# A change to a kernel

A Trainium2 kernel in Tile. Each change is traced through the code before it is run; then its result is given, and at the end why.

## The inputs

From the reference program:

~~~python
D_MODEL = 1024
BATCH = 1
SEQ = 512
DEPTH = 1
NORM_EPS = 1e-6
CHUNK = 128
N_BRANCHES = 2
GMLP_WIDTH = D_MODEL
GMLP_GROUPS = 8
GMLP_GROUP_DIM = GMLP_WIDTH // GMLP_GROUPS
SSM_EXPAND = 2
D_INNER = SSM_EXPAND * D_MODEL
HEAD_DIM = 64
N_SSM_HEADS = D_INNER // HEAD_DIM
N_SSM_GROUPS = 8
HEADS_PER_GROUP = N_SSM_HEADS // N_SSM_GROUPS
D_STATE = 128
CONV_WIDTH = 4
CONV_DIM = D_INNER + 2 * N_SSM_GROUPS * D_STATE
SSM_NORM_GROUP = D_INNER // N_SSM_GROUPS
D_FF = 4 * D_MODEL
IN_PROJ_DIM = 2 * GMLP_WIDTH + D_INNER + CONV_DIM + N_SSM_HEADS + N_BRANCHES * D_MODEL
_SPLITS = tuple(np.cumsum([2 * GMLP_WIDTH, D_INNER, CONV_DIM, N_SSM_HEADS]).tolist())
kernel_name = "hybrid_gmlp_ssd_gated_block"
_first_inputs = setup_inputs
_narrow_inputs = setup_inputs
~~~

The reference program's inputs, by name, type and shape:

~~~text
x: float32 [1, 512, 1024]
norm_mix_g: float32 [1, 1024]
w_in: float32 [1, 1024, 10272]
conv_w: float32 [1, 4, 1, 4096]
conv_b: float32 [1, 4096]
dt_bias: float32 [1, 32]
a_log: float32 [1, 32]
d_skip: float32 [1, 32]
ssm_norm_g: float32 [1, 2048]
v_norm_g: float32 [1, 1024]
v_norm_b: float32 [1, 1024]
w_spatial: float32 [1, 8, 128, 128]
b_spatial: float32 [1, 8, 128]
b_gates: float32 [1, 2048]
w_proj_a: float32 [1, 1024, 1024]
w_proj_b: float32 [1, 2048, 1024]
w_out: float32 [1, 1024, 1024]
norm_mlp_g: float32 [1, 1024]
w_mlp_up: float32 [1, 1024, 4096]
w_mlp_down: float32 [1, 4096, 1024]
norm_final_g: float32 [1024]
~~~

## The kernel

This version passes the check below.

~~~python
import heapq
from contextlib import ExitStack
import numpy as np
import concourse.bass as bass
import concourse.tile as tile
from concourse import mybir
from concourse._compat import with_exitstack
F32 = mybir.dt.float32
F32R = mybir.dt.float32r
AF = mybir.ActivationFunctionType
ALU = mybir.AluOpType
PSUM = bass.MemoryType.PSUM
DRAM = bass.MemoryType.DRAM
P = 128
T = 512
NT = T // P
DM = 1024
KD = DM // P
NH = 32
NG = 8
R = NH // NG
HD = 64
DFF = 4096
EPS = 1e-6
SA, SI, SB, SC = 8, 7, 8, 8
N2D = 10
WARM = 2, 0
PV_CONVW, PV_CONVB, PV_BG, PV_SSMG = 0, 128, 160, 176
PV_N = 192
SL = 1024
@with_exitstack
def block_kernel(ctx: ExitStack, tc: tile.TileContext, x, w_all, wspt, pvec, hvec, g_mix, g_mlp, g_fin, v_g, v_b,
                 b_sp, out):
    nc = tc.nc
    def pool(name, bufs=1, **kw):
        return tc.tile_pool(name=name, bufs=bufs, reuse_waits="tile", **kw)
    const = ctx.enter_context(pool("const"))
    wpool = ctx.enter_context(pool("wpool"))
    ps = ctx.enter_context(pool("ps", space=PSUM))
    dram = ctx.enter_context(pool("dram", space=DRAM))
    small = ctx.enter_context(pool("small"))
    dtp = ctx.enter_context(pool("dtp"))
    big = ctx.enter_context(pool("big"))
    ctx.enter_context(tc.manual_schedule(engines={mybir.EngineType.PE}))
    def acc_tile():
        return ps.tile([P, T], F32, tag="acc", name="acc", bufs=4)
    def sm_tile():
        return ps.tile([P, T], F32, tag="sm", name="sm", bufs=4)
    class Slabs:
        def __init__(self):
            self.ready, self.raws, self.loaded, self.made = [], [], 0, 0
            self.n = w_all.shape[0]
        def load(self):
            if self.loaded < self.n:
                raw = wpool.tile([P, SL], F32, tag="wraw", name="wraw", bufs=2)
                nc.sync.dma_start(raw, w_all[self.loaded])
                self.raws.append(raw)
                self.loaded += 1
        def make(self, lo_eng=None):
            if self.made == self.n:
                return
            if not self.raws:
                self.load()
            raw = self.raws.pop(0)
            hi = wpool.tile([P, SL], F32R, tag="whi", name="whi", bufs=4)
            lo = wpool.tile([P, SL], F32R, tag="wlo", name="wlo", bufs=4)
            nc.scalar.copy(hi, raw)
            (lo_eng or nc.vector).tensor_sub(lo, raw, hi.bitcast(F32))
            self.ready.append((hi, lo))
            self.made += 1
        def ahead(self, n):
            while len(self.ready) < n and self.made < self.n:
                self.make()
        def take(self, ahead=2):
            if not self.ready:
                self.make()
            s = self.ready.pop(0)
            self.ahead(ahead)
            return s
    slabs = Slabs()
    class Weave:
        def __init__(self):
            self.now, self.due, self.seq = 0.0, [], 0
        def at(self, delay, fn):
            heapq.heappush(self.due, (self.now + delay, self.seq, fn))
            self.seq += 1
        def step(self, d=1.0):
            self.now += d
            while self.due and self.due[0][0] <= self.now:
                heapq.heappop(self.due)[2]()
        def flush(self):
            while self.due:
                heapq.heappop(self.due)[2]()
    wv = Weave()
    def mm3(o, st, mv, first, last, d=1.0):
        nc.tensor.matmul(o, st[0], mv[1], start=first, stop=False)
        nc.tensor.matmul(o, st[1], mv[0], start=False, stop=False)
        nc.tensor.matmul(o, st[0], mv[0], start=False, stop=last)
        wv.step(d)
    def cut(pair, *idx):
        return tuple(a[(slice(None),) + idx] for a in pair)
    def wk(w, k, n=P):
        return cut(w, slice(k * n, (k + 1) * n))
    def tsl(t):
        return slice(t * P, (t + 1) * P)
    def tok_major(actT, evac, order="slabs"):
        accs = [acc_tile() for _ in range(NT)]
        def unit(t, kk, w):
            for j in range(2):
                k = 2 * kk + j
                mm3(accs[t], cut(actT, k, tsl(t)), wk(w, j, T), k == 0, k == KD - 1)
        if order == "slabs":
            for kk in range(4):
                w = slabs.take()
                for t in range(NT):
                    unit(t, kk, w)
                    if kk == 3:
                        evac(t, accs[t])
        else:
            w = slabs.take()
            for t in range(NT):
                unit(t, 0, w)
            ws = [slabs.take(0) for _ in range(3)]
            slabs.ahead(1)
            for t in range(NT):
                for kk in (1, 2, 3):
                    unit(t, kk, ws[kk - 1])
                evac(t, accs[t])
    def chan_major(actT, evac, n=1, ahead=2):
        for i in range(n):
            w = slabs.take(ahead)
            acc = acc_tile()
            for k in range(KD):
                mm3(acc, wk(w, k), cut(actT, k), k == 0, k == KD - 1)
            evac(i, acc)
    pv = const.tile([P, PV_N], F32, name="pv")
    hv = const.tile([P, 96], F32, name="hv")
    def rms_scale(ss):
        ms = small.tile([P, 1], F32, tag="rms_ms", name="rms_ms", bufs=4)
        nc.vector.tensor_scalar(ms, ss, 1.0 / DM, EPS, ALU.mult, ALU.add)
        rs = small.tile([P, 1], F32, tag="rms_rs", name="rms_rs", bufs=4)
        nc.gpsimd.tensor_tensor(rs, ms, mhalf[:, :1], ALU.pow)
        return rs
    def rms_norm(xt, gs, work):
        sq = work.tile([P, DM], F32, tag="rms_sq", name="rms_sq", bufs=1)
        ss = small.tile([P, 1], F32, tag="rms_ss", name="rms_ss", bufs=4)
        nc.scalar.activation(sq, xt, AF.Square, accum_out=ss)
        rs = rms_scale(ss)
        h = work.tile([P, DM], F32, tag="rms_h", name="rms_h", bufs=2)
        for b in range(2):
            hb = slice(b * T, (b + 1) * T)
            nc.vector.scalar_tensor_tensor(h[:, hb], xt[:, hb], rs, gs[b], ALU.mult, ALU.mult)
        return h
    def half_T(h, t, b, actT):
        pt = sm_tile()
        for j in range(4):
            nc.tensor.transpose(pt[:, tsl(j)], h[:, tsl(4 * b + j)], ident)
        ptv = pt.rearrange("p (j q) -> p j q", j=4)
        hi, lo = cut(actT, slice(4 * b, 4 * b + 4), tsl(t))
        nc.scalar.copy(hi, ptv)
        nc.vector.tensor_sub(lo, ptv, hi.bitcast(F32))
    def to_T(h, t, actT):
        for b in range(2):
            half_T(h, t, b, actT)
    ht_cm = pool("htp")
    htp = ht_cm.__enter__()
    hT = tuple(htp.tile([P, KD, T], F32R, name=n) for n in ("hTh", "hTl"))
    mA = big.tile([P, KD, T], F32, tag="big", name="mA")
    NC = NT * NH
    dt, ddt, ecs, cdec, cs = (dtp.tile([P, NT, NH], F32, name=n) for n in ("dt", "ddt", "ecs", "cdec", "cs"))
    csd = dram.tile([NT, NH, P], F32, name="csd")
    def flat(a):
        return a.rearrange("p t h -> p (t h)")
    ya_cm = pool("ya")
    yap = ya_cm.__enter__()
    yA = tuple(yap.tile([P, KD, T], F32R, name=n) for n in ("yah", "yal"))
    gm_cm = pool("gm")
    gm = gm_cm.__enter__()
    v = gm.tile([P, NT, DM], F32, name="v")
    ph0_cm = pool("ph0")
    ph0 = ph0_cm.__enter__()
    grow = ph0.tile([1, DM], F32, name="grow")
    xts = [ph0.tile([P, DM], F32, tag="xt", name="xt", bufs=4) for _ in range(NT)]
    halves = [slice(0, T), slice(T, DM)]
    with tc.manual_schedule():
        nc.scalar.dma_start(grow, g_mix[None, :])
        def load_x(t, parts=1):
            for b in range(parts):
                hb = slice(b * DM // parts, (b + 1) * DM // parts)
                nc.sync.dma_start(xts[t][:, hb], x[t * P:(t + 1) * P, hb])
        raws = [wpool.tile([P, SL], F32, tag="wraw", name="wraw", bufs=2) for _ in range(2)]
        load_x(0, 2)
        load_x(1)
        for i in range(2):
            for b in range(2):
                nc.sync.dma_start(raws[i][:, halves[b]], w_all[i, :, halves[b]])
        load_x(2)
        load_x(3)
        nc.sync.dma_start(hv, hvec.partition_broadcast(P))
        slabs.loaded = slabs.made = 2
        ones = const.tile([P, P], F32, name="ones")
        nc.gpsimd.memset(ones, 1.0)
        ident = const.tile([P, P], F32, name="ident")
        nc.gpsimd.affine_select(ident, ones, pattern=[[-1, P]], base=0, channel_multiplier=1,
                                compare_op=ALU.is_equal, fill=0.0)
        mhalf = const.tile([P, 4], F32, name="mhalf")
        nc.gpsimd.memset(mhalf, -0.5)
        triu = const.tile([P, P], F32, name="triu")
        nc.gpsimd.affine_select(triu, ones, pattern=[[1, P]], base=0, channel_multiplier=-1,
                                compare_op=ALU.is_ge, fill=0.0)
        warm = acc_tile()
        def keep_warm(n):
            for _ in range(n):
                nc.tensor.matmul(warm[:, :P], ident, ident, start=True, stop=True)
        keep_warm(WARM[0])
        gps = []
        for b in range(2):
            gp = sm_tile()
            nc.tensor.matmul(gp, ones[0:1, :], grow[:, halves[b]], start=True, stop=True)
            gps.append(gp)
        keep_warm(WARM[1])
        hs, rs = [], []
        sq = ph0.tile([P, DM], F32, tag="rms_sq", name="rms_sq", bufs=1)
        parts = [tuple(wpool.tile([P, SL], F32R, tag=n, name=n, bufs=4) for n in ("whi", "wlo")) for _ in range(2)]
        def square(t, n=1):
            ss = [small.tile([P, 1], F32, tag="rms_ss", name="rms_ss", bufs=4) for _ in range(n)]
            for b in range(n):
                hb = slice(b * DM // n, (b + 1) * DM // n)
                nc.scalar.activation(sq[:, hb], xts[t][:, hb], AF.Square, accum_out=ss[b])
            if n == 2:
                nc.vector.tensor_add(ss[0], ss[0], ss[1])
            rs.append(rms_scale(ss[0]))
        def gain(t):
            h = ph0.tile([P, DM], F32, tag="rms_h", name="rms_h", bufs=2)
            for b in range(2):
                nc.vector.scalar_tensor_tensor(h[:, halves[b]], xts[t][:, halves[b]], rs[t], gps[b], ALU.mult, ALU.mult)
            hs.append(h)
        def part(i, b, eng):
            if eng is None:
                nc.scalar.copy(parts[i][0][:, b], raws[i][:, b])
            else:
                eng.tensor_sub(parts[i][1][:, b], raws[i][:, b], parts[i][0][:, b].bitcast(F32))
        accs = [acc_tile() for _ in range(NT)]
        def vstep(t, k):
            w = cut(parts[k // 2], halves[k % 2])
            st = cut(hT, k, tsl(t))
            for i, (a, b) in enumerate(((0, 0), (1, 0), (0, 1))):
                nc.tensor.matmul(accs[t], st[a], w[b], start=k == 0 and i == 0, stop=False)
            wv.step()
        def hi_part(i, b):
            part(i, halves[b], None)
        def lo_part(i, b, eng):
            part(i, halves[b], eng)
        square(0, 2)
        gain(0)
        square(1)
        hi_part(0, 0)
        half_T(hs[0], 0, 0, hT)
        lo_part(0, 0, nc.gpsimd)
        hi_part(0, 1)
        half_T(hs[0], 0, 1, hT)
        lo_part(0, 1, nc.gpsimd)
        vstep(0, 0)
        vstep(0, 1)
        gain(1)
        for b in range(2):
            hi_part(1, b)
        lo_part(1, 0, nc.vector)
        lo_part(1, 1, nc.gpsimd)
        square(2)
        to_T(hs[1], 1, hT)
        vstep(0, 2)
        vstep(0, 3)
        gain(2)
        square(3)
        for k in range(2):
            vstep(1, k)
        to_T(hs[2], 2, hT)
        for k in range(2, 4):
            vstep(1, k)
        gain(3)
        for k in range(2):
            vstep(2, k)
        to_T(hs[3], 3, hT)
        for k in range(2, 4):
            vstep(2, k)
        slabs.make()
        slabs.make()
        for k in range(4):
            vstep(3, k)
    def vunit(t, kk, w):
        for j in range(2):
            k = 2 * kk + j
            mm3(accs[t], cut(hT, k, tsl(t)), wk(w, j, T), k == 0, k == KD - 1)
    for kk in (2, 3):
        w = slabs.take()
        for t in range(NT):
            vunit(t, kk, w)
            if kk == 3:
                nc.scalar.activation(v[:, t, 0:T], accs[t], AF.Gelu)
    ph0_cm.__exit__(None, None, None)
    nc.sync.dma_start(pv, pvec)
    dtw_cm = pool("dtw")
    dtw = dtw_cm.__enter__()
    xr = dtw.tile([P, NT, NH], F32, name="dt_x")
    da = dtw.tile([P, NT, NH], F32, name="dt_da")
    def dt_evac(_, acc):
        dtT = dtw.tile([NH, T], F32, name="dtT")
        nc.scalar.copy(dtT, acc[0:NH, :])
        def token_major():
            tp = sm_tile()
            for t in range(NT):
                nc.tensor.transpose(tp[:, t * NH:(t + 1) * NH], dtT[:, tsl(t)], ident[0:NH, 0:NH])
            nc.vector.tensor_tensor(xr, tp[:, :NC].rearrange("p (t h) -> p t h", t=NT),
                                    hv[:, None, 0:32].broadcast_to([P, NT, NH]), ALU.add)
            xf = flat(xr)
            ax, e, d, u, u2, q = (dtw.tile([P, NC], F32, name=f"dt_{i}") for i in range(6))
            nc.vector.scalar_tensor_tensor(ax, xf, -1.0, xf, ALU.mult, ALU.max)
            nc.scalar.activation(e, ax, AF.Exp, scale=-1.0)
            aexp = dtw.tile([P, NH], F32, name="dt_a")
            nc.scalar.activation(aexp, hv[:, 32:64], AF.Exp)
            nc.vector.tensor_scalar_add(d, e, 2.0)
            nc.vector.reciprocal(d, d)
            nc.vector.tensor_mul(u, e, d)
            nc.vector.tensor_mul(u2, u, u)
            nc.vector.tensor_scalar_mul(q, u2, 1.0 / 15.0)
            for m in (13, 11, 9, 7, 5, 3):
                nc.vector.scalar_tensor_tensor(q, q, 1.0 / m, u2, ALU.add, ALU.mult)
            nc.vector.scalar_tensor_tensor(q, q, 1.0, u, ALU.add, ALU.mult)
            nc.vector.tensor_scalar_max(xf, xf, 0.0)
            nc.vector.scalar_tensor_tensor(flat(dt), q, 2.0, xf, ALU.mult, ALU.add)
            nc.vector.tensor_tensor(da, dt, aexp[:, None, :].broadcast_to([P, NT, NH]), ALU.mult)
            nc.vector.tensor_scalar_mul(flat(da), flat(da), -1.0)
        def cumulate():
            cps = sm_tile()
            nc.tensor.matmul(cps[:, 0:NC], triu, flat(da), start=True, stop=True)
            nc.tensor.matmul(cps[:, NC:2 * NC], ones, flat(da), start=True, stop=True)
            nc.vector.tensor_copy(flat(cs), cps[:, 0:NC])
            nc.scalar.activation(flat(ecs), cps[:, 0:NC], AF.Exp)
            nc.scalar.activation(flat(cdec), cps[:, NC:2 * NC], AF.Exp)
            nc.vector.tensor_sub(flat(ddt), cps[:, NC:2 * NC], flat(cs))
            nc.scalar.activation(flat(ddt), flat(ddt), AF.Exp)
            nc.vector.tensor_mul(flat(ddt), flat(ddt), flat(dt))
        def store():
            tps = sm_tile()
            nc.tensor.transpose(tps[:, 0:P], flat(cs), ident)
            csT = dtw.tile([P, P], F32, name="csT")
            nc.vector.tensor_copy(csT, tps[:, 0:P])
            nc.sync.dma_start(csd.rearrange("t h l -> (t h) l"), csT)
        wv.at(4, token_major)
        wv.at(26, cumulate)
        wv.at(34, store)
    chan_major(hT, dt_evac)
    gm2_cm = pool("gm2")
    gm2 = gm2_cm.__enter__()
    wsp = gm2.tile([P, NG, P], F32, name="wsp")
    nc.sync.dma_start(wsp, wspt)
    nc.gpsimd.tensor_tensor(wsp, wsp, triu[:, None, :].broadcast_to([P, NG, P]), ALU.mult)
    bsp = gm2.tile([P, NG, P], F32, name="bsp")
    nc.sync.dma_start(bsp, b_sp.partition_broadcast(P))
    vgb = gm2.tile([P, DM], F32, name="vgb")
    nc.sync.dma_start(vgb, v_g.partition_broadcast(P))
    vbb = gm2.tile([P, DM], F32, name="vbb")
    nc.sync.dma_start(vbb, v_b.partition_broadcast(P))
    def v_evac(t, acc):
        nc.scalar.activation(v[:, t, T:2 * T], acc, AF.Gelu)
        st = small.tile([P, 2, 6], F32, tag="bnst", name="bnst", bufs=2)
        for i in range(2):
            nc.vector.bn_stats(st[:, i, :], v[:, t, i * T:(i + 1) * T])
        mv = small.tile([P, 2], F32, tag="bnmv", name="bnmv", bufs=2)
        nc.vector.bn_aggr(mv, st.rearrange("p a b -> p (a b)"))
        rs = small.tile([P, 1], F32, tag="bnrs", name="bnrs", bufs=2)
        nc.vector.tensor_scalar_add(mv[:, 1:2], mv[:, 1:2], EPS)
        nc.gpsimd.tensor_tensor(rs, mv[:, 1:2], mhalf[:, :1], ALU.pow)
        nc.vector.scalar_tensor_tensor(v[:, t, :], v[:, t, :], mv[:, 0:1], vgb, ALU.subtract, ALU.mult)
        nc.vector.scalar_tensor_tensor(v[:, t, :], v[:, t, :], rs, vbb, ALU.mult, ALU.add)
    tok_major(hT, v_evac)
    def ga_evac(n, acc):
        nc.scalar.activation(mA[:, n, :], acc, AF.Sigmoid, bias=pv[:, PV_BG + n:PV_BG + n + 1])
    chan_major(hT, ga_evac, KD)
    wv.flush()
    for g in range(NG):
        s = gm.tile([P, NT, P], F32, tag="s", name="s", bufs=2)
        def mix(g=g, s=s):
            sp = sm_tile()
            for t in range(NT):
                nc.tensor.matmul(sp[:, tsl(t)], v[:, t, tsl(g)], wsp[:, g, :], start=True, stop=True)
            nc.vector.tensor_tensor(s, sp.rearrange("p (t q) -> p t q", t=NT),
                                    bsp[:, g:g + 1, :].broadcast_to([P, NT, P]), ALU.add)
        def u_evac(_, acc, g=g, s=s):
            u = gm.tile([P, T], F32, tag="u", name="u", bufs=2)
            nc.scalar.activation(u, acc, AF.Gelu)
            sf = s.rearrange("p t q -> p (t q)")
            nc.vector.tensor_mul(sf, sf, u)
            nc.scalar.copy(yA[0][:, g, :], sf)
            nc.vector.tensor_sub(yA[1][:, g, :], sf, yA[0][:, g, :].bitcast(F32))
        wv.at(2, mix)
        chan_major(hT, u_evac)
    gm2_cm.__exit__(None, None, None)
    dtw_cm.__exit__(None, None, None)
    gm_cm.__exit__(None, None, None)
    def pa_evac(n, acc):
        nc.vector.tensor_mul(mA[:, n, :], acc, mA[:, n, :])
    chan_major(yA, pa_evac, KD)
    ya_cm.__exit__(None, None, None)
    ybp_cm = pool("ybp")
    ybp = ybp_cm.__enter__()
    yB = tuple(ybp.tile([P, KD, T], F32R, name=n) for n in ("yBh", "yBl"))
    pB = ybp.tile([P, KD, T], F32, name="pB")
    sd_cm = pool("ssd")
    sd = sd_cm.__enter__()
    zcur = {}
    def z_pair(gp):
        zs = sd.tile([P, NT, T], F32, tag="zs", name="zs", bufs=1)
        zcur[gp] = zs
        def z_evac(t, acc):
            nc.scalar.activation(zs[:, t, :], acc, AF.Silu)
        tok_major(hT, z_evac)
    def xbc(g):
        xc = sd.tile([P, 4, T], F32, tag="xc", name="xc", bufs=2)
        def conv(i, acc):
            ct = (2 * g, 2 * g + 1, 16 + g, 24 + g)[i]
            cw = pv[:, PV_CONVW + 4 * ct:PV_CONVW + 4 * ct + 4]
            cv = sd.tile([P, T], F32, tag="cv", name="cv", bufs=2)
            nc.scalar.activation(cv, acc, AF.Identity, scale=cw[:, 3:4], bias=pv[:, PV_CONVB + ct:PV_CONVB + ct + 1])
            for s_ in (1, 2, 3):
                nc.vector.scalar_tensor_tensor(cv[:, s_:], acc[:, :T - s_], cw[:, 3 - s_:4 - s_], cv[:, s_:],
                                               ALU.mult, ALU.add)
            nc.scalar.activation(xc[:, i, :], cv, AF.Silu)
        chan_major(hT, conv, 4)
        return xc
    def ssd(g, xc, last_delay=None):
        h0, h1 = R * g, R * (g + 1)
        st = {}
        def bc(a, c):
            return a[:, c, h0:h1].unsqueeze(2).broadcast_to([P, R, HD])
        def r4(a):
            return a.rearrange("p (r d) -> p r d", r=R)
        def stage_a(c):
            if c == 0:
                st["yg"] = sd.tile([P, NT, 256], F32, tag="yg", name="yg", bufs=2)
                st["ss"] = small.tile([P, NT], F32, tag="yss", name="yss", bufs=2)
            cl = tsl(c)
            csb = sd.tile([P, R, P], F32, tag="csb", name="csb", bufs=2)
            nc.sync.dma_start(csb, csd[c, h0:h1, :].partition_broadcast(P))
            sx = sm_tile()
            nc.tensor.matmul(sx[:, 3 * P:4 * P], xc[:, 2, cl], xc[:, 3, cl], start=True, stop=True)
            for i in range(3):
                nc.tensor.transpose(sx[:, tsl(i)], xc[:, i, cl], ident)
            lm = sd.tile([P, R, P], F32, tag="lm", name="lm", bufs=2)
            for r in range(R):
                nc.vector.tensor_scalar(lm[:, r, :], csb[:, r, :], cs[:, c, h0 + r:h0 + r + 1], 0.0,
                                        ALU.subtract, ALU.min)
            lmf = lm.rearrange("p r q -> p (r q)")
            nc.scalar.activation(lmf, lmf, AF.Exp)
            xb = sd.tile([P, 3 * P], F32, tag="xb", name="xb", bufs=2)
            nc.scalar.copy(xb, sx[:, 0:3 * P])
            xb4 = r4(xb[:, 0:256])
            cbm = sd.tile([P, P], F32, tag="cbm", name="cbm", bufs=2)
            nc.vector.tensor_mul(cbm, sx[:, 3 * P:4 * P], triu)
            nc.vector.tensor_tensor(lm, lm, cbm[:, None, :].broadcast_to([P, R, P]), ALU.mult)
            xdt = sd.tile([P, R, HD], F32, tag="xdt", name="xdt", bufs=2)
            nc.gpsimd.tensor_tensor(xdt, xb4, bc(dt, c), ALU.mult)
            if c < NT - 1:
                xdd = sd.tile([P, R, HD], F32, tag="xdd", name="xdd", bufs=2)
                nc.gpsimd.tensor_tensor(xdd, xb4, bc(ddt, c), ALU.mult)
            else:
                xdd = None
            xD = sd.tile([P, 256], F32, tag="xD", name="xD", bufs=2)
            nc.gpsimd.tensor_tensor(r4(xD), xb4, hv[:, 64 + h0:64 + h1].unsqueeze(2).broadcast_to([P, R, HD]), ALU.mult)
            st[c] = lm, xb, xdt, xdd, xD
        def stage_b(c):
            lm, xb, xdt, xdd, xD = st.pop(c)
            yp = sm_tile()
            hs = st.get("hs")
            if c < NT - 1:
                stp = sm_tile()
                nc.tensor.matmul(stp[:, 0:256], xb[:, 256:384], xdd.rearrange("p r d -> p (r d)"), start=True, stop=True)
                hn = sd.tile([P, 256], F32, tag="hs", name="hs", bufs=2)
                if c == 0:
                    nc.vector.tensor_copy(hn, stp[:, 0:256])
                else:
                    nc.vector.tensor_tensor(r4(hn), r4(hs), bc(cdec, c), ALU.mult)
                    nc.vector.tensor_add(hn, hn, stp[:, 0:256])
                st["hs"] = hn
            if c > 0:
                nc.tensor.matmul(yp[:, 256:512], xc[:, 3, tsl(c)], hs, start=True, stop=True)
            for r in range(R):
                nc.tensor.matmul(yp[:, r * HD:(r + 1) * HD], lm[:, r, :], xdt[:, r, :], start=True, stop=True)
            yv = st["yg"][:, c, :]
            if c > 0:
                nc.vector.tensor_tensor(r4(yv), r4(yp[:, 256:512]), bc(ecs, c), ALU.mult)
                nc.gpsimd.tensor_tensor(xD, xD, yv, ALU.add)
            nc.vector.tensor_add(yv, yp[:, 0:256], xD)
            nc.vector.tensor_mul(yv, yv, zcur[g // 2][:, c, (g % 2) * 256:(g % 2) * 256 + 256])
            sq = sd.tile([P, 256], F32, tag="ysq", name="ysq", bufs=1)
            nc.scalar.activation(sq, yv, AF.Square, accum_out=st["ss"][:, c:c + 1])
            if c == NT - 1:
                ss = st["ss"]
                rs = small.tile([P, NT], F32, tag="yrs", name="yrs", bufs=2)
                nc.vector.tensor_scalar(ss, ss, 1.0 / 256, EPS, ALU.mult, ALU.add)
                nc.gpsimd.tensor_tensor(rs, ss, mhalf, ALU.pow)
                for c_ in range(NT):
                    nc.vector.tensor_scalar_mul(st["yg"][:, c_, :], st["yg"][:, c_, :], rs[:, c_:c_ + 1])
        def stage_c(j):
            tp = sm_tile()
            for c in range(NT):
                nc.tensor.transpose(tp[:, tsl(c)], st["yg"][:, c, tsl(j)], ident)
            i = 2 * g + j
            sg = pv[:, PV_SSMG + i:PV_SSMG + i + 1]
            hi, lo = cut(yB, i % KD)
            nc.scalar.activation(hi, tp, AF.Copy, scale=sg)
            nc.vector.scalar_tensor_tensor(lo, tp, sg, hi.bitcast(F32), ALU.mult, ALU.subtract)
        for c in range(NT):
            wv.at(SA + SI * c, lambda c=c: stage_a(c))
            wv.at(SA + SI * c + SB, lambda c=c: stage_b(c))
        for j in range(2):
            wv.at(last_delay or SA + SI * 3 + SB + SC + j, lambda j=j: stage_c(j))
    def pb1_evac(n, acc):
        nc.scalar.copy(pB[:, n, :], acc)
    for g in range(NG):
        xc = xbc(g)
        if g % 2 == 0:
            z_pair(g // 2)
        ssd(g, xc, last_delay=KD * KD + 2 if g == 4 else None)
        if g == 4:
            chan_major(yB, pb1_evac, KD)
    def gb_evac(n, acc):
        sg = sd.tile([P, T], F32, tag="cv", name="sgb", bufs=2)
        nc.scalar.activation(sg, acc, AF.Sigmoid, bias=pv[:, PV_BG + KD + n:PV_BG + KD + n + 1])
        nc.vector.tensor_mul(pB[:, n, :], pB[:, n, :], sg)
        nc.vector.tensor_add(mA[:, n, :], mA[:, n, :], pB[:, n, :])
        nc.vector.tensor_copy(pB[:, n, :], sg)
    chan_major(hT, gb_evac, KD)
    wv.flush()
    sd_cm.__exit__(None, None, None)
    mg_cm = pool("mg", side="right")
    mg = mg_cm.__enter__()
    mg_t = tuple(mg.tile([P, KD, T], F32R, name=n) for n in ("mh", "ml"))
    def pb2_evac(n, acc):
        m = mg.tile([P, T], F32, tag="m", name="m", bufs=2)
        nc.vector.tensor_mul(m, acc, pB[:, n, :])
        nc.vector.tensor_add(m, m, mA[:, n, :])
        hi, lo = cut(mg_t, n)
        nc.scalar.copy(hi, m)
        nc.vector.tensor_sub(lo, m, hi.bitcast(F32))
    chan_major(yB, pb2_evac, KD)
    x1 = big.tile([P, NT, DM], F32, tag="big", name="x1")
    for t in range(NT):
        nc.sync.dma_start(x1[:, t, :], x[t * P:(t + 1) * P, :])
    def res_evac(nh):
        def evac(t, acc):
            xs = x1[:, t, nh * T:(nh + 1) * T]
            nc.vector.tensor_add(xs, acc, xs)
        return evac
    ybp_cm.__exit__(None, None, None)
    ht_cm.__exit__(None, None, None)
    tok_major(mg_t, res_evac(0))
    n2 = ctx.enter_context(pool("n2"))
    gbc = n2.tile([P, DM], F32, name="gbc2")
    nc.sync.dma_start(gbc, g_mlp.partition_broadcast(P))
    gfb = n2.tile([P, DM], F32, name="gfb")
    nc.sync.dma_start(gfb, g_fin.partition_broadcast(P))
    h2T = tuple(n2.tile([P, KD, T], F32R, name=n) for n in ("h2h", "h2l"))
    def n2_evac(t, acc):
        res_evac(1)(t, acc)
        h = rms_norm(x1[:, t, :], (gbc[:, 0:T], gbc[:, T:DM]), n2)
        wv.at(N2D, lambda: to_T(h, t, h2T))
    tok_major(mg_t, n2_evac, order="tokens")
    mg_cm.__exit__(None, None, None)
    mp_cm = pool("mlp")
    mp = mp_cm.__enter__()
    for qd in range(4):
        aT = tuple(mp.tile([P, KD, T], F32R, tag=n, name=n, bufs=1) for n in ("ah", "al"))
        def up_evac(n, acc):
            r_ = mp.tile([P, T], F32, tag="relu", name="relu", bufs=2)
            nc.scalar.activation(r_, acc, AF.Relu)
            nc.vector.tensor_mul(r_, r_, r_)
            hi, lo = cut(aT, n)
            nc.scalar.copy(hi, r_)
            nc.vector.tensor_sub(lo, r_, hi.bitcast(F32))
        if qd == 0:
            ws = [slabs.take(0) for _ in range(4)]
            accs = [acc_tile() for _ in range(4)]
            for hf in range(2):
                hc = slice(hf * 256, (hf + 1) * 256)
                for n in range(4):
                    for k in range(KD):
                        mm3(accs[n][:, hc], wk(ws[n], k), cut(h2T, k, hc), k == 0, k == KD - 1, d=0.5)
                    if hf == 1:
                        up_evac(n, accs[n])
                        slabs.ahead(min(n + 1, 2))
            chan_major(h2T, lambda i, acc: up_evac(4 + i, acc), 4)
        else:
            chan_major(h2T, up_evac, KD)
        if qd < 3:
            for nh in range(2):
                tok_major(aT, res_evac(nh))
    ss = [small.tile([P, 1], F32, tag="fss", name="fss", bufs=8) for _ in range(2 * NT)]
    def fin(nh):
        def evac(t, acc):
            res_evac(nh)(t, acc)
            xs = x1[:, t, nh * T:(nh + 1) * T]
            sq = n2.tile([P, DM], F32, tag="rms_sq", name="rms_sq", bufs=1)
            nc.scalar.activation(sq[:, 0:T], xs, AF.Square, accum_out=ss[2 * t + nh])
            if nh == 0:
                nc.vector.tensor_mul(xs, xs, gfb[:, 0:T])
                return
            nc.vector.tensor_add(ss[2 * t], ss[2 * t], ss[2 * t + 1])
            rs = rms_scale(ss[2 * t])
            o = n2.tile([P, DM], F32, tag="rms_h", name="rms_h", bufs=2)
            nc.scalar.activation(o[:, 0:T], x1[:, t, 0:T], AF.Copy, scale=rs)
            nc.sync.dma_start(out[t * P:(t + 1) * P, 0:T], o[:, 0:T])
            nc.vector.scalar_tensor_tensor(o[:, T:DM], xs, rs, gfb[:, T:DM], ALU.mult, ALU.mult)
            nc.sync.dma_start(out[t * P:(t + 1) * P, T:DM], o[:, T:DM])
        return evac
    tok_major(aT, fin(0))
    tok_major(aT, fin(1), order="tokens")
    mp_cm.__exit__(None, None, None)
def _stationary(w):
    k, n = w.shape
    return w.reshape(k // P, P, n // P, P).transpose(2, 1, 0, 3).reshape(n // P, P, k)
def _moving(w):
    k, n = w.shape
    return w.reshape(k // 256, 2, P, n // T, T).transpose(3, 0, 2, 1, 4).reshape(n // T, k // 256, P, SL)
def _layout(x, norm_mix_g, w_in, conv_w, conv_b, dt_bias, a_log, d_skip, ssm_norm_g, v_norm_g, v_norm_b,
            w_spatial, b_spatial, b_gates, w_proj_a, w_proj_b, w_out, norm_mlp_g, w_mlp_up, w_mlp_down, norm_final_g):
    w = w_in[0]
    uv, z, xbc, dt, gates = np.split(w, [2048, 4096, 8192, 8224], axis=1)
    mv = _moving(uv[:, 1024:])
    mz = _moving(z)
    xt = _stationary(xbc)
    gt = _stationary(gates)
    dtw = np.zeros((P, KD, P), dt.dtype)
    dtw[:, :, :NH] = dt.reshape(KD, P, NH).transpose(1, 0, 2)
    stream = [mv[0], dtw.reshape(1, P, SL), mv[1], gt[:8], _stationary(uv[:, :1024]), _stationary(w_proj_a[0])]
    for g in range(NG):
        stream.append(xt[[2 * g, 2 * g + 1, 16 + g, 24 + g]])
        if g % 2 == 0:
            stream.append(mz[g // 2])
        if g == 4:
            stream.append(_stationary(w_proj_b[0][:1024]))
    stream += [gt[8:], _stationary(w_proj_b[0][1024:])]
    mo = _moving(w_out[0])
    up = _stationary(w_mlp_up[0])
    stream += [mo[0], mo[1]]
    for qd in range(4):
        dn = _moving(w_mlp_down[0][1024 * qd:1024 * (qd + 1)])
        stream += [up[8 * qd:8 * qd + 8], dn[0], dn[1]]
    cw = conv_w[0, :, 0, :].reshape(4, 32, P).transpose(2, 1, 0).reshape(P, 128)
    pvec = np.concatenate([cw, conv_b[0].reshape(32, P).T, b_gates[0].reshape(16, P).T,
                           ssm_norm_g[0].reshape(16, P).T], axis=1)
    return {
        "x": x[0],
        "w_all": np.concatenate(stream, axis=0),
        "wspt": w_spatial[0].transpose(2, 0, 1),
        "pvec": pvec,
        "hvec": np.concatenate([dt_bias[0], a_log[0], d_skip[0]]),
        "g_mix": norm_mix_g[0], "g_mlp": norm_mlp_g[0], "g_fin": norm_final_g,
        "v_g": v_norm_g[0], "v_b": v_norm_b[0], "b_sp": b_spatial[0],
    }
def kernel(**inputs):
    import concourse.bacc as bacc
    from concourse.bass_utils import run_bass_kernel_spmd
    host = {k: np.ascontiguousarray(v) for k, v in _layout(**{k: np.asarray(v) for k, v in inputs.items()}).items()}
    nc = bacc.Bacc("TRN2", target_bir_lowering=False, num_devices=1)
    args = [nc.dram_tensor(f"in_{k}", a.shape, mybir.dt.from_np(a.dtype), kind="ExternalInput").ap()
            for k, a in host.items()]
    args.append(nc.dram_tensor("out_0", (T, DM), F32, kind="ExternalOutput").ap())
    with tile.TileContext(nc) as tc:
        block_kernel(tc, *args)
    r = run_bass_kernel_spmd(nc, [{f"in_{k}": a for k, a in host.items()}], core_ids=[0])
    return np.asarray(r.results[0]["out_0"]).reshape(1, T, DM)
~~~

## The check

Each version is built for the chip and then run in the instruction-level simulator with its race detector on. The run must end, and the outputs must be finite and agree with the reference within bounds. A version can fail by a data race, a semaphore race, a deadlock, NaN or inf, wrong values, a read of memory that it has not written, or a refusal by the build. The simulator fills memory that was never written with NaN and refuses most reads of bytes that still belong to an earlier tile. Tile gives a tile its slot at its first write; tiles of one tag take their slots in the order in which the code first writes them, while other ready work may be reordered; a deadlock over slots is found when the kernel is built.

## Change 1, to the kernel above

~~~diff
--- before.py
+++ after.py
@@ -28,8 +28,10 @@
 PV_CONVW, PV_CONVB, PV_BG, PV_SSMG = 0, 128, 160, 176
 PV_N = 192
 SL = 1024
+VW = 352
+NV = 12
 @with_exitstack
-def block_kernel(ctx: ExitStack, tc: tile.TileContext, x, w_all, wspt, pvec, hvec, g_mix, g_mlp, g_fin, v_g, v_b,
+def block_kernel(ctx: ExitStack, tc: tile.TileContext, x, w_v, w_all, wspt, pvec, hvec, g_mix, g_mlp, g_fin, v_g, v_b,
                  b_sp, out):
     nc = tc.nc
     def pool(name, bufs=1, **kw):
@@ -49,11 +51,15 @@
     class Slabs:
         def __init__(self):
             self.ready, self.raws, self.loaded, self.made = [], [], 0, 0
-            self.n = w_all.shape[0]
+            self.n = NV + w_all.shape[0]
         def load(self):
             if self.loaded < self.n:
                 raw = wpool.tile([P, SL], F32, tag="wraw", name="wraw", bufs=2)
-                nc.sync.dma_start(raw, w_all[self.loaded])
+                if self.loaded < NV:
+                    raw = raw[:, :2 * VW]
+                    nc.sync.dma_start(raw, w_v[self.loaded])
+                else:
+                    nc.sync.dma_start(raw, w_all[self.loaded - NV])
                 self.raws.append(raw)
                 self.loaded += 1
         def make(self, lo_eng=None):
@@ -62,8 +68,9 @@
             if not self.raws:
                 self.load()
             raw = self.raws.pop(0)
-            hi = wpool.tile([P, SL], F32R, tag="whi", name="whi", bufs=4)
-            lo = wpool.tile([P, SL], F32R, tag="wlo", name="wlo", bufs=4)
+            n = raw.shape[-1]
+            hi = wpool.tile([P, SL], F32R, tag="whi", name="whi", bufs=4)[:, :n]
+            lo = wpool.tile([P, SL], F32R, tag="wlo", name="wlo", bufs=4)[:, :n]
             nc.scalar.copy(hi, raw)
             (lo_eng or nc.vector).tensor_sub(lo, raw, hi.bitcast(F32))
             self.ready.append((hi, lo))
@@ -103,12 +110,12 @@
         return cut(w, slice(k * n, (k + 1) * n))
     def tsl(t):
         return slice(t * P, (t + 1) * P)
-    def tok_major(actT, evac, order="slabs"):
-        accs = [acc_tile() for _ in range(NT)]
+    def tok_major(actT, evac, order="slabs", n=T):
+        accs = [acc_tile()[:, :n] for _ in range(NT)]
         def unit(t, kk, w):
             for j in range(2):
                 k = 2 * kk + j
-                mm3(accs[t], cut(actT, k, tsl(t)), wk(w, j, T), k == 0, k == KD - 1)
+                mm3(accs[t], cut(actT, k, tsl(t)), wk(w, j, n), k == 0, k == KD - 1, n / T)
         if order == "slabs":
             for kk in range(4):
                 w = slabs.take()
@@ -167,7 +174,7 @@
     hT = tuple(htp.tile([P, KD, T], F32R, name=n) for n in ("hTh", "hTl"))
     mA = big.tile([P, KD, T], F32, tag="big", name="mA")
     NC = NT * NH
-    dt, ddt, ecs, cdec, cs = (dtp.tile([P, NT, NH], F32, name=n) for n in ("dt", "ddt", "ecs", "cdec", "cs"))
+    dt, ddt, ecs, cdec, ncs = (dtp.tile([P, NT, NH], F32, name=n) for n in ("dt", "ddt", "ecs", "cdec", "ncs"))
     csd = dram.tile([NT, NH, P], F32, name="csd")
     def flat(a):
         return a.rearrange("p t h -> p (t h)")
@@ -189,11 +196,12 @@
                 hb = slice(b * DM // parts, (b + 1) * DM // parts)
                 nc.sync.dma_start(xts[t][:, hb], x[t * P:(t + 1) * P, hb])
         raws = [wpool.tile([P, SL], F32, tag="wraw", name="wraw", bufs=2) for _ in range(2)]
+        vh = [slice(0, VW), slice(VW, 2 * VW)]
         load_x(0, 2)
         load_x(1)
         for i in range(2):
             for b in range(2):
-                nc.sync.dma_start(raws[i][:, halves[b]], w_all[i, :, halves[b]])
+                nc.sync.dma_start(raws[i][:, vh[b]], w_v[i, :, vh[b]])
         load_x(2)
         load_x(3)
         nc.sync.dma_start(hv, hvec.partition_broadcast(P))
@@ -240,17 +248,17 @@
                 nc.scalar.copy(parts[i][0][:, b], raws[i][:, b])
             else:
                 eng.tensor_sub(parts[i][1][:, b], raws[i][:, b], parts[i][0][:, b].bitcast(F32))
-        accs = [acc_tile() for _ in range(NT)]
+        accs = [acc_tile()[:, :VW] for _ in range(NT)]
         def vstep(t, k):
-            w = cut(parts[k // 2], halves[k % 2])
+            w = cut(parts[k // 2], vh[k % 2])
             st = cut(hT, k, tsl(t))
             for i, (a, b) in enumerate(((0, 0), (1, 0), (0, 1))):
                 nc.tensor.matmul(accs[t], st[a], w[b], start=k == 0 and i == 0, stop=False)
-            wv.step()
+            wv.step(VW / T)
         def hi_part(i, b):
-            part(i, halves[b], None)
+            part(i, vh[b], None)
         def lo_part(i, b, eng):
-            part(i, halves[b], eng)
+            part(i, vh[b], eng)
         square(0, 2)
         gain(0)
         square(1)
@@ -288,31 +296,24 @@
         slabs.make()
         for k in range(4):
             vstep(3, k)
-    def vunit(t, kk, w):
-        for j in range(2):
-            k = 2 * kk + j
-            mm3(accs[t], cut(hT, k, tsl(t)), wk(w, j, T), k == 0, k == KD - 1)
-    for kk in (2, 3):
-        w = slabs.take()
-        for t in range(NT):
-            vunit(t, kk, w)
-            if kk == 3:
-                nc.scalar.activation(v[:, t, 0:T], accs[t], AF.Gelu)
     ph0_cm.__exit__(None, None, None)
     nc.sync.dma_start(pv, pvec)
     dtw_cm = pool("dtw")
     dtw = dtw_cm.__enter__()
     xr = dtw.tile([P, NT, NH], F32, name="dt_x")
     da = dtw.tile([P, NT, NH], F32, name="dt_da")
-    def dt_evac(_, acc):
-        dtT = dtw.tile([NH, T], F32, name="dtT")
-        nc.scalar.copy(dtT, acc[0:NH, :])
-        def token_major():
-            tp = sm_tile()
-            for t in range(NT):
-                nc.tensor.transpose(tp[:, t * NH:(t + 1) * NH], dtT[:, tsl(t)], ident[0:NH, 0:NH])
-            nc.vector.tensor_tensor(xr, tp[:, :NC].rearrange("p (t h) -> p t h", t=NT),
-                                    hv[:, None, 0:32].broadcast_to([P, NT, NH]), ALU.add)
+    cs = dtw.tile([P, NT, NH], F32, name="cs")
+    for kk in (2, 3):
+        w = slabs.take()
+        for t in range(NT):
+            for j in range(2):
+                k = 2 * kk + j
+                mm3(accs[t], cut(hT, k, tsl(t)), wk(w, j, VW), k == 0, k == KD - 1, VW / T)
+            if kk == 3:
+                nc.scalar.activation(v[:, t, 0:VW - NH], accs[t][:, NH:VW], AF.Gelu)
+                nc.vector.tensor_add(xr[:, t, :], accs[t][:, 0:NH], hv[:, 0:NH])
+    def dt_side():
+        def softplus():
             xf = flat(xr)
             ax, e, d, u, u2, q = (dtw.tile([P, NC], F32, name=f"dt_{i}") for i in range(6))
             nc.vector.scalar_tensor_tensor(ax, xf, -1.0, xf, ALU.mult, ALU.max)
@@ -336,6 +337,7 @@
             nc.tensor.matmul(cps[:, 0:NC], triu, flat(da), start=True, stop=True)
             nc.tensor.matmul(cps[:, NC:2 * NC], ones, flat(da), start=True, stop=True)
             nc.vector.tensor_copy(flat(cs), cps[:, 0:NC])
+            nc.vector.tensor_scalar_mul(flat(ncs), flat(cs), -1.0)
             nc.scalar.activation(flat(ecs), cps[:, 0:NC], AF.Exp)
             nc.scalar.activation(flat(cdec), cps[:, NC:2 * NC], AF.Exp)
             nc.vector.tensor_sub(flat(ddt), cps[:, NC:2 * NC], flat(cs))
@@ -347,10 +349,10 @@
             csT = dtw.tile([P, P], F32, name="csT")
             nc.vector.tensor_copy(csT, tps[:, 0:P])
             nc.sync.dma_start(csd.rearrange("t h l -> (t h) l"), csT)
-        wv.at(4, token_major)
-        wv.at(26, cumulate)
-        wv.at(34, store)
-    chan_major(hT, dt_evac)
+        softplus()
+        wv.at(20, cumulate)
+        wv.at(28, store)
+    dt_side()
     gm2_cm = pool("gm2")
     gm2 = gm2_cm.__enter__()
     wsp = gm2.tile([P, NG, P], F32, name="wsp")
@@ -363,7 +365,7 @@
     vbb = gm2.tile([P, DM], F32, name="vbb")
     nc.sync.dma_start(vbb, v_b.partition_broadcast(P))
     def v_evac(t, acc):
-        nc.scalar.activation(v[:, t, T:2 * T], acc, AF.Gelu)
+        nc.scalar.activation(v[:, t, DM - VW:DM], acc, AF.Gelu)
         st = small.tile([P, 2, 6], F32, tag="bnst", name="bnst", bufs=2)
         for i in range(2):
             nc.vector.bn_stats(st[:, i, :], v[:, t, i * T:(i + 1) * T])
@@ -374,7 +376,10 @@
         nc.gpsimd.tensor_tensor(rs, mv[:, 1:2], mhalf[:, :1], ALU.pow)
         nc.vector.scalar_tensor_tensor(v[:, t, :], v[:, t, :], mv[:, 0:1], vgb, ALU.subtract, ALU.mult)
         nc.vector.scalar_tensor_tensor(v[:, t, :], v[:, t, :], rs, vbb, ALU.mult, ALU.add)
-    tok_major(hT, v_evac)
+    def v_mid(t, acc):
+        nc.scalar.activation(v[:, t, VW - NH:2 * VW - NH], acc, AF.Gelu)
+    tok_major(hT, v_mid, n=VW)
+    tok_major(hT, v_evac, n=VW)
     def ga_evac(n, acc):
         nc.scalar.activation(mA[:, n, :], acc, AF.Sigmoid, bias=pv[:, PV_BG + n:PV_BG + n + 1])
     chan_major(hT, ga_evac, KD)
@@ -436,9 +441,19 @@
             return a[:, c, h0:h1].unsqueeze(2).broadcast_to([P, R, HD])
         def r4(a):
             return a.rearrange("p (r d) -> p r d", r=R)
+        def two(a, n, tag, bufs):
+            hi, lo = (sd.tile([P, n], F32R, tag=tag + x_, name=tag + x_, bufs=bufs) for x_ in "hl")
+            nc.scalar.copy(hi, a)
+            nc.vector.tensor_sub(lo, a, hi.bitcast(F32))
+            return hi, lo
+        def mm3s(o, a, b):
+            nc.tensor.matmul(o, a[0], b[1], start=True, stop=False)
+            nc.tensor.matmul(o, a[1], b[0], start=False, stop=False)
+            nc.tensor.matmul(o, a[0], b[0], start=False, stop=True)
         def stage_a(c):
             if c == 0:
-                st["yg"] = sd.tile([P, NT, 256], F32, tag="yg", name="yg", bufs=2)
+                st["cT"] = two(xc[:, 3, :], T, "cT", 1)
+                st["yg"] = sd.tile([P, NT, 256], F32, tag="yg", name="yg", bufs=1)
                 st["ss"] = small.tile([P, NT], F32, tag="yss", name="yss", bufs=2)
             cl = tsl(c)
             csb = sd.tile([P, R, P], F32, tag="csb", name="csb", bufs=2)
@@ -448,34 +463,32 @@
             for i in range(3):
                 nc.tensor.transpose(sx[:, tsl(i)], xc[:, i, cl], ident)
             lm = sd.tile([P, R, P], F32, tag="lm", name="lm", bufs=2)
+            nc.gpsimd.affine_select(csb, csb, pattern=[[0, R], [1, P]], base=0, channel_multiplier=-1,
+                                    compare_op=ALU.is_ge, fill=-1e30)
             for r in range(R):
-                nc.vector.tensor_scalar(lm[:, r, :], csb[:, r, :], cs[:, c, h0 + r:h0 + r + 1], 0.0,
-                                        ALU.subtract, ALU.min)
-            lmf = lm.rearrange("p r q -> p (r q)")
-            nc.scalar.activation(lmf, lmf, AF.Exp)
-            xb = sd.tile([P, 3 * P], F32, tag="xb", name="xb", bufs=2)
-            nc.scalar.copy(xb, sx[:, 0:3 * P])
-            xb4 = r4(xb[:, 0:256])
-            cbm = sd.tile([P, P], F32, tag="cbm", name="cbm", bufs=2)
-            nc.vector.tensor_mul(cbm, sx[:, 3 * P:4 * P], triu)
-            nc.vector.tensor_tensor(lm, lm, cbm[:, None, :].broadcast_to([P, R, P]), ALU.mult)
+                nc.scalar.activation(lm[:, r, :], csb[:, r, :], AF.Exp, bias=ncs[:, c, h0 + r:h0 + r + 1])
+            xb = sd.tile([P, 256], F32, tag="xb", name="xb", bufs=2)
+            nc.scalar.copy(xb, sx[:, 0:256])
+            xb4 = r4(xb)
+            nc.vector.tensor_tensor(lm, lm, sx[:, None, 3 * P:4 * P].broadcast_to([P, R, P]), ALU.mult)
+            if c < NT - 1:
+                bT = two(sx[:, 2 * P:3 * P], P, "bT", 2)
             xdt = sd.tile([P, R, HD], F32, tag="xdt", name="xdt", bufs=2)
             nc.gpsimd.tensor_tensor(xdt, xb4, bc(dt, c), ALU.mult)
             if c < NT - 1:
-                xdd = sd.tile([P, R, HD], F32, tag="xdd", name="xdd", bufs=2)
-                nc.gpsimd.tensor_tensor(xdd, xb4, bc(ddt, c), ALU.mult)
-            else:
-                xdd = None
+                xdd = sd.tile([P, 256], F32, tag="xdd", name="xdd", bufs=1)
+                nc.gpsimd.tensor_tensor(r4(xdd), xb4, bc(ddt, c), ALU.mult)
+                st["s", c] = bT, two(xdd, 256, "xdd2", 2)
             xD = sd.tile([P, 256], F32, tag="xD", name="xD", bufs=2)
             nc.gpsimd.tensor_tensor(r4(xD), xb4, hv[:, 64 + h0:64 + h1].unsqueeze(2).broadcast_to([P, R, HD]), ALU.mult)
-            st[c] = lm, xb, xdt, xdd, xD
+            st[c] = lm, xdt, xD
         def stage_b(c):
-            lm, xb, xdt, xdd, xD = st.pop(c)
+            lm, xdt, xD = st.pop(c)
             yp = sm_tile()
             hs = st.get("hs")
             if c < NT - 1:
                 stp = sm_tile()
-                nc.tensor.matmul(stp[:, 0:256], xb[:, 256:384], xdd.rearrange("p r d -> p (r d)"), start=True, stop=True)
+                mm3s(stp[:, 0:256], *st["s", c])
                 hn = sd.tile([P, 256], F32, tag="hs", name="hs", bufs=2)
                 if c == 0:
                     nc.vector.tensor_copy(hn, stp[:, 0:256])
@@ -484,7 +497,9 @@
                     nc.vector.tensor_add(hn, hn, stp[:, 0:256])
                 st["hs"] = hn
             if c > 0:
-                nc.tensor.matmul(yp[:, 256:512], xc[:, 3, tsl(c)], hs, start=True, stop=True)
+                mm3s(yp[:, 256:512], cut(st["cT"], tsl(c)), st["h2"])
+            if c < NT - 1:
+                st["h2"] = two(hn, 256, "hs2", 2)
             for r in range(R):
                 nc.tensor.matmul(yp[:, r * HD:(r + 1) * HD], lm[:, r, :], xdt[:, r, :], start=True, stop=True)
             yv = st["yg"][:, c, :]
@@ -493,8 +508,7 @@
                 nc.gpsimd.tensor_tensor(xD, xD, yv, ALU.add)
             nc.vector.tensor_add(yv, yp[:, 0:256], xD)
             nc.vector.tensor_mul(yv, yv, zcur[g // 2][:, c, (g % 2) * 256:(g % 2) * 256 + 256])
-            sq = sd.tile([P, 256], F32, tag="ysq", name="ysq", bufs=1)
-            nc.scalar.activation(sq, yv, AF.Square, accum_out=st["ss"][:, c:c + 1])
+            nc.scalar.activation(xD, yv, AF.Square, accum_out=st["ss"][:, c:c + 1])
             if c == NT - 1:
                 ss = st["ss"]
                 rs = small.tile([P, NT], F32, tag="yrs", name="yrs", bufs=2)
@@ -627,13 +641,12 @@
             w_spatial, b_spatial, b_gates, w_proj_a, w_proj_b, w_out, norm_mlp_g, w_mlp_up, w_mlp_down, norm_final_g):
     w = w_in[0]
     uv, z, xbc, dt, gates = np.split(w, [2048, 4096, 8192, 8224], axis=1)
-    mv = _moving(uv[:, 1024:])
+    vd = np.concatenate([dt, uv[:, 1024:]], axis=1)
+    wv = vd.reshape(KD // 2, 2, P, 3, VW).transpose(3, 0, 2, 1, 4).reshape(NV, P, 2 * VW)
     mz = _moving(z)
     xt = _stationary(xbc)
     gt = _stationary(gates)
-    dtw = np.zeros((P, KD, P), dt.dtype)
-    dtw[:, :, :NH] = dt.reshape(KD, P, NH).transpose(1, 0, 2)
-    stream = [mv[0], dtw.reshape(1, P, SL), mv[1], gt[:8], _stationary(uv[:, :1024]), _stationary(w_proj_a[0])]
+    stream = [gt[:8], _stationary(uv[:, :1024]), _stationary(w_proj_a[0])]
     for g in range(NG):
         stream.append(xt[[2 * g, 2 * g + 1, 16 + g, 24 + g]])
         if g % 2 == 0:
@@ -652,6 +665,7 @@
                            ssm_norm_g[0].reshape(16, P).T], axis=1)
     return {
         "x": x[0],
+        "w_v": wv,
         "w_all": np.concatenate(stream, axis=0),
         "wspt": w_spatial[0].transpose(2, 0, 1),
         "pvec": pvec,
~~~

### Trace

1. The hunks in order.
 - Constants `VW = 352`, `NV = 12`, and a new input `w_v`.
 - `Slabs`: count, load source, slices `[:, :2 * VW]` of `wraw`, and `[:, :n]` of `whi`/`wlo`.
 - `tok_major` gains `n`: `acc` slices and step size.
 - `cs` becomes `ncs` in `dtp`.
 - First loads, `parts`, `vstep`: offsets `vh`.
 - `vunit` is removed; its loop moves below `ph0_cm.__exit__`; `cs` moves to `dtw`; `xr` is filled from `accs`.
 - `dtT` and its transposes go; `softplus`, `cumulate`, `store` are re-timed.
 - `v_evac` columns change; `v_mid` and a third V pass appear.
 - SSD: `two`, `mm3s`, tags `cTh/l`, `bTh/l`, `xdd2h/l`, `hs2h/l`; `yg` and `xdd` go to one slot; `cbm` and `ysq` go; masking moves to `affine_select` on `csb`.
 - Host: `vd`, `w_v`, a shorter `stream`.

2. Host layout. `vd` has 32 + 1024 = 1056 = 3*352 columns. `vd.reshape(KD // 2, 2, P, 3, VW)` has 4*2*128 = 1024 rows. After the transpose the axes are (block, kk, p, j, col), so `w_v[4*block+kk]` is [128, 704] with row k = 2kk+j at columns j*352. `wk(w, j, n)` with n = 352 reads exactly that. The dict order x, w_v, w_all matches the signature. The local `wv` there is a numpy array and does not meet the `Weave` object.

3. Slab counts. `slabs.loaded = slabs.made = 2`; `raws[0]`, `raws[1]` hold `w_v[0]`, `w_v[1]`. Two `slabs.make()` calls bring slabs 2 and 3. The loop `for kk in (2, 3)` takes 2 and 3; `v_mid` takes 4..7; `v_evac` takes 8..11; then `w_all[12 - NV]` = `w_all[0]` = `gt[0]`, the first slab of `ga_evac`. The `whi` slots are 4: two `parts`, two ready. Slab 4 reuses the slot of `parts[0]`, whose last reader, `vstep(3, 1)`, is earlier on PE. Unwritten columns 704..1023 are outside every slice read. Counts agree.

4. Columns of V. Block 0 is dt in 0..31 and V 0..319 in 32..351: `v[:, t, 0:VW - NH]` is 0:320 from `accs[t][:, NH:VW]`. `v_mid` writes 320:672, `v_evac` writes 672:1024. `bn_stats` reads 0:512 and 512:1024 only in `v_evac`, when all three are written for that t. No gap remains.

5. Does `xr` equal the old one? Output rows of `accs[t]` are tokens, because `cut(hT, k, tsl(t))` is stationary, so columns 0..31 are dt per head, and `hv[:, 0:NH]` is dt_bias. `nc.vector.tensor_add` has one PSUM and one SBUF input, which is legal. ACT and DVE both read that bank with no data edge; the Trainium skill (PSUM) says such reads collide if simultaneous, but Tile's bank tracker orders any same-bank pair of two engines within a tensor, and both read the one tile `accs[t]`. The accumulation is opened by `start=k == 0 and i == 0` and closed at k = 7.

6. Is `ph0` released too soon? Its tiles (`xts`, `hs`, `grow`) are read by `gain` and the transposes, all written before the exit; `dtw` allocations over it wait on tile releases. The moved loop touches `hT`, slabs, `accs`, `v`, `xr`, `hv` only. No late reader of `ph0` exists.

7. `cs` in `dtw`: its uses are `cumulate` and `store`, timed 20 and 28. The two V passes step 22 + 22 (32*0.6875 each) and `wv.flush()` precedes `dtw_cm.__exit__`. `store` starts after `cumulate`. `ncs` lives in `dtp` and is written in `cumulate`, before the first `stage_a`.

8. Mask. The value q - p >= 0 is kept over pattern `[[0, R], [1, P]]` with multiplier -1, which is the same half as `triu`. ACT then forms exp(cs[q] - cs[p]) with the bias from `ncs`. Kept arguments are at most about 0 since `da` is negative. Masked ones are -1e30, and Exp gives 0 there; no infinity arises, so no 0*inf in the product with `sx`. `affine_select` works on SBUF on GpSimd, in place after the DMA: a plain RAW edge. The lm product reads one PSUM operand, broadcast by a zero step.

9. `two` and `mm3s`. `bT` comes from `sx[:, 256:384]`, the transpose of `xc[:, 2, cl]`, formerly `xb[:, 256:384]`. The subtraction has one PSUM input. `cT` slices `tsl(c)` are [state, token], as before. For h2: at c = 1 `mm3s` uses `st["h2"]` from c = 0, and only afterwards is it replaced; at c = 3 nothing new is built, and `hn` is untouched. Each three-term sum keeps hi*hi plus both cross terms, so precision resembles `mm3`.

10. Does any start flag break a sum in `yp`? `mm3s(yp[:, 256:512], ...)` runs three matmuls with no `wv.step`, then four single matmuls with start=True in the same bank. The skill's PSUM page says `first_mm` clears bits, not data, over the bank; the upper sum is already finished. `stp` is another bank. Closed.

11. Slot order over time t after `ssd(g)`: a(c) at 8, 15, 22, 29; b(c) at 16, 23, 30, 37; `stage_c` at 45, 46. The earliest next `ssd` is at 32, so its a(0) is at 40 and b(0) at 48.
 - `cT`, one slot: last read at 37, rewritten at 40.
 - `yg`, one slot: its `tile()` call at 40 precedes the `stage_c` reads at 45 and 46, a suspected deadlock. The slot is only claimed at the first write, `nc.vector.tensor_add(yv, yp[:, 0:256], xD)` in b(0) at 48. PE keeps code order, so the transposes come first.
 - For g = 4 `stage_c` is at 66; the next b(0) is at 64 + 32 + 16 = 112.
 - `bT`, `xdd2`, two slots: a(2) at 22 follows b(0) at 16.
 - `hs2`: c = 2 reuses the slot last read at b(1).
 - `xdd`, one slot: its readers are the two instructions in `two`, right behind it.
 No wait points at later PE work.

12. `xD` as Square output: its last reader is the `tensor_add` that makes `yv`, which Square itself reads. Shapes are both [128, 256].

13. Space in SSD, bytes per partition (small tiles taken at 32).
 - `sd`: zs 8192, xc 16384, cv 4096, cT 4096, yg 4096, csb 4096, lm 4096, xb 2048, bT 2048, xdt 2048, xdd 1024, xdd2 4096, xD 2048, hs 2048, hs2 4096 = 64512.
 - Rest: const 2720, wpool 40960, small 1024, dtp 2560, big 16384, htp 32768, ybp 49152 = 145568.
 - Total 210080 against about 212992 (208 KiB in the skill's SBUF page). It fits with 2912 to spare. The former total was 203936: +14336 new, -8192 removed.
 Tight, but under the limit.

14. Weighing. No write is missing, slot orders close, and the algebra is unchanged. The riskiest new access is `yg` with one slot, closed by its first write falling in b(0) at 48, after `stage_c` at 46. The remaining doubts are the 2.9 KB space margin and builder acceptance of the zero-step select pattern. The forecast is a pass.

Verdict before the run: it passes the check (chance of passing: 83 in 100).

### Result

The version passed the check.

## Why change 1 passed

A near version produced NaN or inf:

~~~text
NonfiniteError: dt.float32@csb_1921_set:[[512, 128], [1, 128]]_acted has 5143 nonfinite elements, 31.390380859375%
~~~

From that version to this one:

~~~diff
--- before.py
+++ after.py
@@ -464,8 +464,8 @@
                 nc.tensor.transpose(sx[:, tsl(i)], xc[:, i, cl], ident)
             lm = sd.tile([P, R, P], F32, tag="lm", name="lm", bufs=2)
+            nc.gpsimd.affine_select(csb, csb, pattern=[[0, R], [1, P]], base=0, channel_multiplier=-1,
+                                    compare_op=ALU.is_ge, fill=-1e30)
             for r in range(R):
                 nc.scalar.activation(lm[:, r, :], csb[:, r, :], AF.Exp, bias=ncs[:, c, h0 + r:h0 + r + 1])
-            nc.gpsimd.affine_select(lm, lm, pattern=[[0, R], [1, P]], base=0, channel_multiplier=-1,
-                                    compare_op=ALU.is_ge, fill=0.0)
             xb = sd.tile([P, 256], F32, tag="xb", name="xb", bufs=2)
             nc.scalar.copy(xb, sx[:, 0:256])
~~~

The exposed place is the decay factor, `nc.scalar.activation(lm[:, r, :], csb[:, r, :], AF.Exp, bias=ncs[...])`. It forms exp(cs[q] − cs[p]). Because `da` is negative, `cs` falls along the chunk. Kept pairs (q ≥ p) have arguments of about 0 or less, while masked pairs have positive ones that can overflow fp32.

The parent clamped them with `0.0, ALU.subtract, ALU.min`, and this change drops that clamp. What replaces it is `affine_select(csb, csb, ..., fill=-1e30)` before the Exp: masked arguments become hugely negative and Exp gives 0.

The near version selected on `lm` with `fill=0.0` after the Exp. Its message names an activation result over `csb`, `[[512, 128], [1, 128]]`: one `csb[:, r, :]` slice, since R*P = 512. 5143 of 16384 values are nonfinite, fewer than the 8128 pairs with q < p, which fits overflow in the masked half.

The rule comes from code and message: the run stops at a nonfinite activation result, even one that a later select is meant to overwrite. Whether the near version's final output would be right on a chip is not run.

The trace in hindsight. The forecast was right. Step 8 decided it: "Masked ones are -1e30, and Exp gives 0" is the protection the near version lacks. It did not add that the removed `ALU.min` with 0.0 had done that job, or that unmasked arguments would overflow.

No step's conclusion is false here. Step 6's list of readers is short: `square` also reads `xts`, and the matmul into `gp`, not `gain` or a transpose, reads `grow`; both are written before the exit, so its conclusion holds.

Step 13's bytes recount to 64512 + 145568 = 210080, leaving 2912, and step 11's times 40, 46 and 48 hold. Step 14 ranked the one-slot `yg` as the riskiest access, while the near run points to the mask. The pass settles its two open doubts for the build and the simulator, the space margin and the zero-step pattern; it settles nothing about a chip.

To carry over. When a change drops a clamp before an exponential and masks instead, check that the mask is applied to the argument before the Exp, because the checker rejects an infinity in an intermediate even where a later select would replace it.
